# A change to a kernel

A Trainium2 kernel in raw Bass. Each change is traced through the code before it is run; then its result is given, and at the end why.

## The inputs

From the reference program:

~~~python
D_MODEL = 1024
BATCH = 1
SEQ = 512
DEPTH = 1
D_CONV = 1024
CONV_WIDTH = 31
RWKV_HEAD = 64
RWKV_HEADS = D_MODEL // RWKV_HEAD
D_RWKV = RWKV_HEADS * RWKV_HEAD
DECAY_LORA = 64
AAA_LORA = 64
TS_WIDTH = 3 * D_RWKV + DECAY_LORA + AAA_LORA
SPLITS = (D_CONV, 2 * D_CONV, 3 * D_CONV, 3 * D_CONV + TS_WIDTH, 3 * D_CONV + TS_WIDTH + D_RWKV, 3 * D_CONV + TS_WIDTH + D_RWKV + D_MODEL)
D_IN = 3 * D_CONV + TS_WIDTH + D_RWKV + 2 * D_MODEL
RWKV_SPLITS = (D_RWKV, 2 * D_RWKV, 3 * D_RWKV, 3 * D_RWKV + DECAY_LORA)
RMS_EPS = 1e-6
LN_EPS = 1e-5
GN_EPS = 64e-5
L2_EPS = 1e-12
DEPTH_2 = 2
CHUNK = 64
N_META = 16
Q_BLOCK = 128
N_A = max(1, DEPTH_2 // 2)
N_B = DEPTH_2 - N_A
N_HEADS = 8
A_HEAD_DIM = D_MODEL // N_HEADS
A_KV_HEADS = 2
IDX_HEADS = 8
IDX_DIM = 64
TOPK_MAX = 256
A_Q = N_HEADS * A_HEAD_DIM
A_KV = A_KV_HEADS * A_HEAD_DIM
A_IDXQ = IDX_HEADS * IDX_DIM
A_IN = A_Q + 2 * A_KV + A_IDXQ + IDX_DIM + IDX_HEADS
B_HEAD_DIM = D_MODEL // (2 * N_HEADS)
def setup_inputs(seed=0):
    out = dict(first_inputs(seed))
    for name, value in second_inputs(seed + 1).items():
        if name != "x":
            out[name + "_2"] = value
    return out
def setup_inputs(seed=0):
    import zlib
    import numpy as np
    out = dict(_drawn_inputs(seed))
    spreads = {}
    factors = {'ada_b': 3.27,
     'conv_b': 7.898,
     'conv_ln_b': 8.0,
     'rwkv_w2': 7.831,
     'rwkv_a0': 3.773,
     'rwkv_gn_b': 7.48,
     'qn_a_2': 5.697,
     'kn_a_2': 5.196,
     'lam_q1_2': 4.857,
     'lam_k1_2': 4.694,
     'lam_q2_2': 6.633,
     'conv_b_2': 4.414,
     'kn_b_2': 3.287,
     'qn_b_2': 3.739,
     'subln_b_2': 2.695}
    for name, (base, spread) in spreads.items():
        noise = np.random.default_rng([zlib.crc32(name.encode()), seed]).standard_normal(out[name].shape)
        drawn = base * np.exp(spread * noise) if base else spread * noise
        out[name] = __import__('jax').numpy.asarray(drawn.astype(out[name].dtype))
    for name, factor in factors.items():
        out[name] = (out[name] * factor).astype(out[name].dtype)
    return out
~~~

## The kernel

This version passes the check below. Parts that the changes do not touch are left out, as marked.

~~~python
from contextlib import ExitStack
from itertools import chain
import math
import numpy as np
import concourse.bass as bass
from concourse import mybir
F32 = mybir.dt.float32
F32R = mybir.dt.float32r
ALU = mybir.AluOpType
ACT = mybir.ActivationFunctionType
P = 128
S = 512
T = 528
HT = 264
LATE = 516
# ... lines 16 to 40 left out
    at = 0
# ... lines 42 to 53 left out
CI, CONE, CBLK, CPAIR, CLEV = 0, 128, 256, 384, 512
# ... lines 55 to 116 left out
SIGNALS = {
    "sums": "x_sum mod_sum table mean_sum var_sum stats_sum meta_sum res_a_sum ffn0_sum res_b_sum",
# ... lines 119 to 123 left out
    "b_sums": "lam_sum kb_sum vb_turned qb_sum ob_sum",
# ... lines 125 to 136 left out
    "act_b": "lam_exp kb_sq kb_log kb_rs Vb qb_sq qb_log qb_rs",
    "act_b_maps": "b_exp b_scaled b_PT_act b_o ob_sq ob_log ob_rs ob_hi",
    "lo_dve": "lo_dve gate_half ada_dve",
    "dve_start": "x_squares x_normed mod_half mod_part mod gsb gs hg h u",
    "dve_pair": "A R K To tap conv cols shift_zero low mix cs dd kk_max dd_gap cs_mid kk k_mod b_raw B rk "
                "Tt Mt To_first bv X XT Rp Ph gn_mean gn_g gn_b os",
    "dve_out": "y mm conv_add conv_sum mean conv_centred conv_sq conv_normed conv_gated y2 gated mixed m x2",
    "dve_norm": "n0 x3_squares stats_0 stats_1 stats_meta",
    "dve_a": "ki_raw wi qi score ka_raw round above equal ranks picked ka va qa_raw qa",
# ... lines 146 to 153 stand in the diff
}
SIGNAL_OF = {step: name for name, steps in SIGNALS.items() for step in steps.split()}
class Tally:
# ... lines 157 to 161 left out
    def up(self, step, *key):
        name = SIGNAL_OF[step]
        n = self.n[name] = self.n.get(name, 0) + 1
        assert not self.known or self.value[(step, *key)] == n, (step, key)
        assert self.known or (step, *key) not in self.value, (step, key)
        self.value[(step, *key)] = n
        return self.sems[name], 1
    def at(self, step, *key):
        assert not self.known or (step, *key) in self.value, (step, key)
        return self.sems[SIGNAL_OF[step]], self.value.get((step, *key), 1)
# ... lines 172 to 174 left out
    def wait_ge(self, sem, value):
        if self.seen.get(id(sem), 0) < value:
            self.seen[id(sem)] = value
            self.engine.wait_ge(sem, value)
# ... lines 179 to 181 left out
def build(nc, wall, xT, vecs, consts, onehot, relt, lora, metaT, outT, gdram, odram):
    ctx = ExitStack()
    with ctx:
        tally = Tally(lambda name: ctx.enter_context(nc.semaphore("s_" + name)))
# ... lines 186 to 194 stand in the diff
        s_raw = [ctx.enter_context(nc.semaphore(f"s_raw{i}")) for i in range(NRAW)]
        s_ada = [ctx.enter_context(nc.semaphore(f"s_ada{i}")) for i in range(16)]
        s_c, s_con, s_x, s_xb, s_tab, s_gd, s_lora, s_od, s_res, s_meta, s_tz, s_out = (
            ctx.enter_context(nc.semaphore(n)) for n in
            ("s_c", "s_con", "s_x", "s_xb", "s_tab", "s_gd", "s_lora", "s_od", "s_res", "s_meta", "s_tz", "s_out"))
        s_ol = [ctx.enter_context(nc.semaphore(n)) for n in ("s_ol0", "s_ol1")]
        cur = [0]
        def keep(name, cols, dt=F32, parts=P):
            t = sb(name, cur[0], cols, dt, parts)
            cur[0] += (cols * 4 + 31) // 32 * 32
            return t
        raw = [keep(f"raw{i}", SLOT) for i in range(NRAW)]
        whi = [keep(f"whi{i}", SLOT, F32R) for i in range(NSPL)]
        wlo = [keep(f"wlo{i}", SLOT, F32R) for i in range(NSPL)]
        vec = keep("vec", NV)
        con = keep("con", NC)
# ... lines 211 to 216 stand in the diff
        def col_of(name, j, n):
            return vec[:, VEC[name] + j:VEC[name] + j + n]
        def cst(first, n=128, parts=P):
            return con[0:parts, first:first + n]
        epscol = {x: con[:, CEPS + n:CEPS + n + 1] for n, x in enumerate(EPS)}
        ident, ones, blk = cst(CI), cst(CONE), cst(CBLK)
        omu, ka1, kk256 = own[:, 0:25], own[:, 25:33], own[:, 33:41]
        hhi = grid(sb("hhi", top, 8 * S, F32R), 8)
        hlo = grid(sb("hlo", top + 16384, 8 * S, F32R), 8)
        u = grid(sb("u", top + 32768, 8 * 542), 8)
        uv = u[:, :, 30:542]
        z1 = top + 32768 + 8 * 542 * 4
        xt = grid(sb("xt", z1, 8 * S), 8)
        sq0 = grid(sb("sq", z1 + 16384, 2 * S), 2)
        acc0 = sb("acc", z1 + 20480, S)
        rstd0 = sb("rstd", z1 + 22528, S)
        hg = grid(sb("hg", z1 + 24576, 2 * S), 2)
        sg = grid(sb("sg", z1 + 28672, 2 * S), 2)
        macc = sb("macc", z1 + 32768, S)
        oh = sb("oh", z1 + 40960, NG, F32, 32)
        rt = sb("rt", z1 + 40960 + NG * 4, 8, F32, 32)
        gsb = sb("gsb", z1 + 40960 + NG * 4 + 32, NG, F32, 8)
        shelf = [top + SLOT * 4 * n for n in range(8)], [z1 + 47104 + SLOT * 4 * n for n in range(8)]
        group_bank = (2, 7, 3, 6, 4, 5)
        early = [sb(f"early{g}{kp}", shelf[g % 2][4 * (g // 2) + kp], SLOT) for g, kp in EARLY]
        sc = small[:, 0:8]
        gs = small[:, 8:16]
        ca = [sb("ca0", z1, S), sb("ca1", z1 + 2048, S)]
        m = [z1 + 4096]
        def tmp(name, cols, parts=P):
            t = sb(name, m[0], cols, F32, parts)
            m[0] += cols * 4
# ... lines 249 to 301 left out
        x2 = grid(sb("x2", z1 + 20480, 8 * S), 8)
        assert HOFF - 2 * 8 * T * 4 >= z1 + 53248
        sq3, acc3 = grid(sb("sq_f", z1 + 44672, 2 * S), 2), grid(sb("acc_f", z1 + 48768, 2 * S), 2)
        rstd3 = sb("rstd_f", z1 + 52864, S)
        sqm = grid(sb("sqm", z1 + 54912, 128), 8)
        NOFF = HOFF - 2 * 8 * T * 4
        m = [top]
        def blockmem(name, cols, dt=F32, parts=P):
            t = sb(name, m[0], cols, dt, parts)
            m[0] += (cols * 4 + 31) // 32 * 32
            assert m[0] <= NOFF, name
            return t
        nhi, nlo = grid(sb("nhi", NOFF, 8 * T, F32R), 8), grid(sb("nlo", NOFF + 8 * T * 4, 8 * T, F32R), 8)
        sq = grid(blockmem("sq3", 2 * T), 2)
        acc, rstd = blockmem("acc3", 536), blockmem("rstd3", 536)
# ... lines 317 to 320 left out
        olo_a = grid(sb("olo_a", m[0], 8 * T, F32R), 8)
# ... lines 322 to 337 left out
        ohi_a = grid(sb("ohi_a", m[0] - 9 * T * 4, 8 * T, F32R), 8)
        sqh, vTb = acc, sq
# ... lines 340 to 349 left out
        olo_b = grid(sb("olo_b", m[0], 8 * T, F32R), 8)
        kB = grid(blockmem("kB", 8 * T), 8)
        Vb = grid(blockmem("Vb", 5 * 1024), 5)
        ohi_b = grid(sb("ohi_b", m[0], 8 * T, F32R), 8)
        qB = grid(blockmem("qB", 8 * T), 8)
        Lb = grid(blockmem("Lb", 6 * T), 6)
        PTb = [grid(blockmem("PTb", 5 * P), 5)]
# ... lines 357 to 362 stand in the diff
                return [(PS[:, b, 0:n], first, n)]
            return [(PS[:, b + p, 0:n // 2], first + p * n // 2, n // 2) for p in range(2)]
        def psv(n, b):
            return PS[:, b, 0:n] if n <= 512 else PS[:, b:b + 2, 0:n // 2]
# ... lines 367 to 370 left out
        def late_rows(i):
            return rows_of(i, T - LATE)
# ... lines 373 to 425 left out
        def tensor(e):
# ... lines 427 to 465 left out
            def x_sum():
                on.wait_ge(s_con, 16)
                on.wait_ge(*at("x_squares", 7))
                e.matmul(PS[:, 1, :], ones, acc0[:, :], start=True, stop=True).then_inc(*up("x_sum"))
# ... lines 470 to 513 left out
            def prep(j):
# ... lines 515 to 523 left out
                e.matmul(PS[:, b, :], blk, tB[:, :], start=True, stop=True).then_inc(*up("kk_sum", j))
# ... lines 525 to 528 left out
            def core(j):
# ... lines 530 to 593 left out
                e.matmul(PS[:, b, :], blk, rr[j % 2][:, :], start=True, stop=True).then_inc(*up("bonus", j))
# ... lines 595 to 640 left out
            def side(j):
# ... lines 642 to 658 left out
                e.matmul(PS[:, b, :], blk, oc[:, :], start=True, stop=True).then_inc(*up("oc_sum", j))
# ... lines 660 to 662 left out
                e.matmul(PS[:, b, :], blk, sqo[:, :], start=True, stop=True).then_inc(*up("gn_sum", j))
# ... lines 664 to 673 left out
            for j in range(8):
# ... lines 675 to 680 left out
                full("rwkv_out", yhi, ylo, halves(S, b), y_ready if j == 0 else None)
                if j == 5:
                    on.wait_ge(*at("oc", 7))
                    on.wait_ge(*at("conv_sum"))
                    e.matmul(PS[:, 6, :], ones, acc2[:, :], start=True, stop=True).then_inc(*up("mean_sum"))
            for j in range(8):
# ... lines 687 to 689 left out
                full("w_in", hhi, hlo, halves(S, b))
                if j == 2:
                    on.wait_ge(*at("conv_sq", 7))
                    e.matmul(PS[:, 7, :], ones, acc1[:, :], start=True, stop=True).then_inc(*up("var_sum"))
            for j in range(8):
                b = j % 4
                on.wait_ge(*(at("gsig", j + 4) if j < 4 else at("gated", j - 4)))
                full("conv_out", yhi, ylo, halves(S, b), (lambda k: on.wait_ge(*at("y2", k))) if j == 0 else None)
            for j in range(8):
                b = j % 4
                on.wait_ge(*(at("gated", j + 4) if j < 4 else at("x2", j - 4)))
                full("out", mhi, mlo, halves(S, b), (lambda k: on.wait_ge(*at("m", k))) if j == 0 else None)
# ... lines 702 to 723 left out
                while later:
                    later.pop(0)()
            def sums(src, n, b, mat):
# ... lines 727 to 732 stand in the diff
                flush()
                return b
# ... lines 735 to 743 stand in the diff
                    on.wait_ge(*at(name + "_squares", 7))
                    bank_free(6, (name + "_log",))
                    sums(acc, n, 6, ones).then_inc(*up(name + "_sum"))
                later.append(rest)
            def first_stats():
                on.wait_ge(*at("x3_squares", 7))
                bank_free(6, ("stats_log",), ("stats_1",))
                e.matmul(PS[:, 6, :], ones, acc3[:, 0, :], start=True, stop=True)
                e.matmul(PS[:, 7, :], ones, acc3[:, 1, :], start=True, stop=True).then_inc(*up("stats_sum"))
                on.wait_ge(*at("meta_sq"))
                bank_free(4, ("stats_meta",))
                for k in range(8):
                    q = e.matmul(PS[:, 5, 0:16], ones, sqm[:, k, :], start=(k == 0), stop=(k == 7))
                q.then_inc(*up("meta_sum"))
            later.append(first_stats)
            def steps_of(what, b, hi_, lo_, rhs=None, k0=0, n=T):
                for k, _ in enumerate(product(what, hi_, lo_, halves(n, b, T - n), rhs, k0=k0)):
# ... lines 761 to 770 left out
            def made_a():
# ... lines 772 to 785 left out
                for name, n in (("ka", 2), ("va", 2), ("qa", 8)):
                    for k in range(n):
                        b = banks[name, k] = pair_of_banks(("Vk", k) if name == "va" else (name + "_log", k))
                        yield from steps_of("a_in", b, nhi, nlo)
                        def norm(name=name, k=k, b=b):
# ... lines 791 to 793 left out
                            else:
                                on.wait_ge(*at(name + "_sq", k))
                                sums(sqh, T, b, ones).then_inc(*up(name + "_sum", k))
# ... lines 797 to 825 left out
            def attend_a():
# ... lines 827 to 842 left out
                def turn(n):
                    h, i = steps[n]
                    q0, nq, w = rows_of(i)
                    L = La[:, n % 3, :]
# ... lines 847 to 880 left out
            def residual(what, name, hi_, lo_, rhs, n, n_units=1, first=0):
                for j in range(8):
                    b = pair_of_banks((name, j))
                    for c in range(n_units):
                        full(what, hi_, lo_, halves(n, b, T - n), (lambda k: on.wait_ge(*at(rhs, k))) if j == 0 else None,
# ... lines 886 to 888 left out
            def ffn(layer, rhs):
                for j in range(22):
                    for n in range(2):
                        normed(f"up{layer}", ("U", layer, j, n), (lambda k: on.wait_ge(*at(rhs, k))) if j == n == 0 else None,
                               (T, LATE)[layer])
                residual(f"down{layer}", f"ffn{layer}", fhi[layer], flo[layer], f"f{layer}", (T, S)[layer], 3)
            residual("a_out", "res_a", ohi_a, olo_a, "oa", T, first=6)
            ffn(0, "res_a_n")
            on.wait_ge(*at("lam_pr"))
            bank_free(4, ("lam_exp",))
# ... lines 899 to 912 stand in the diff
                    yield from steps_of("b_kv", b, nhi, nlo)
                    def turn_vb(h=h, b=b):
                        on.wait_ge(*at("vb", h))
                        turn_v(vTb[:, h % 2, :], b).then_inc(*up("vb_turned", h))
                    later.append(turn_vb)
                    yield
                for j in range(8):
                    b = pair_of_banks(("res_b1", j))
                    yield from steps_of("b_out", b, ohi_b, olo_b, (lambda k: on.wait_ge(*at("ob", k))) if j == 0 else None, n=LATE)
                    yield
            def attend():
# ... lines 924 to 931 left out
                def scores(n, maps):
                    h, i = steps[n]
                    q0, nq, w = late_rows(i)
                    on.wait_ge(*at("qb", h))
                    on.wait_ge(*at("kb", h))
                    wide = w > 512
                    for s in maps:
                        scores_free((4, 5) if wide else (4 + s,), ("b_max", n, s))
                    m_ = HT if wide else 136 if w > 144 else min(w, 72)
                    for lo in range(0, w, m_):
                        hi_ = min(lo + m_, w)
                        for s in maps:
                            out = PS[0:nq, 4 + lo // HT, 0:HT] if wide else PS[0:nq, 4 + s, lo:hi_]
                            q = e.matmul(out, qB[rowsof[s], h, q0:q0 + nq], kB[rowsof[s], h, lo:hi_], start=True, stop=True)
                            if hi_ == w:
                                q.then_inc(*up("b_scores", n, s))
                def turn(n):
                    h, i = steps[n]
                    q0, nq, w = late_rows(i)
                    L = Lb[:, 2 * (n % 3), :]
                    whole, rem = w // P, w % P
                    b, c0 = rest_at(w)
                    on.wait_ge(*at("b_weights", n))
# ... lines 955 to 977 left out
                for n in range(N + 6):
# ... lines 979 to 985 left out
                    if wide:
                        scores(n, (1,))
                    yield
                    if 2 <= n <= N + 1:
# ... lines 990 to 998 stand in the diff
            residual("b_out", "res_b", ohi_b, olo_b, "ob", LATE, first=4)
            ffn(1, "res_b_n")
            flush()
            assert count.next == NU
        def scalar(e):
# ... lines 1004 to 1010 left out
            def act(out, src, func, **kw):
                if func in (ACT.Ln, ACT.Exp):
                    log_exp()
                elif func in (ACT.Sigmoid, ACT.Silu, ACT.Tanh):
                    table[0] = func
                return e.activation(out, src, func, **kw)
# ... lines 1017 to 1031 left out
            def power(dst, n, b, scale, eps, log, rsqrt):
                log_exp()
                dst = dst[:, T - n:T] if n > S else dst[:, 0:n]
                act(sv(dst, n), psv(n, b), ACT.Ln, scale=scale, bias=epscol[eps]).then_inc(*up(*log))
                on.wait_ge(*at(*log))
                act(dst, dst, ACT.Exp, scale=-0.5).then_inc(*up(*rsqrt))
            on.wait_ge(s_c, 16)
            act(sc, vec[:, VEC["c"]:VEC["c"] + 8], ACT.Silu).then_inc(*up("sc"))
            for k in range(8):
# ... lines 1041 to 1043 left out
                act(sq0[:, k % 2, :], xt[:, k, :], ACT.Square).then_inc(*up("x_sq", k))
# ... lines 1045 to 1100 left out
            def prep(j):
# ... lines 1102 to 1105 left out
                on.wait_ge(*at("cols"))
                on.wait_ge(*at("mix", j, 1))
                act(tB[:, :], kx[j % 2][:, :], ACT.Square, scale=kk256[:, j:j + 1]).then_inc(*up("kk_sq", j))
# ... lines 1109 to 1129 left out
            def core(j):
                def turned(name, dst, step):
                    on.wait_ge(*at("turned", name, j))
                    act(dst[:, :, :], by4(PS[:, banks[name, j], :]), ACT.Copy).then_inc(*up(step, j))
# ... lines 1134 to 1172 left out
            def side(j):
# ... lines 1174 to 1182 left out
                act(sqo[:, :], oc[:, :], ACT.Square).then_inc(*up("gn_sq", j))
# ... lines 1184 to 1204 left out
            def squares(*ks):
                for k in ks:
# ... lines 1207 to 1209 left out
                    act(t1b[:, k % 2, :], uv[:, k, :], ACT.Square).then_inc(*up("conv_square", k))
# ... lines 1211 to 1241 left out
            for j in range(8):
# ... lines 1243 to 1253 left out
                act(sq3[:, 0, :], x2[:, j, :], ACT.Square)
                act(sq3[:, 1, :], Hx[:, j, :], ACT.Square).then_inc(*up("x3_sq", j))
            act(sqm[:, :, :], H[:, :, 0:16], ACT.Square).then_inc(*up("meta_sq"))
# ... lines 1257 to 1262 left out
                flush()
            def head_norm(name, k, dst, b, scale, prior):
                flush()
# ... lines 1266 to 1271 stand in the diff
                    power(sqh, LATE, 4, scale, 1e-6, (name + "_log", k), (name + "_rs", k))
                later.append(rest)
            def norm_end(name, n):
                def rest():
                    on.wait_ge(*at(name + "_sum"))
# ... lines 1277 to 1294 left out
            def turned_v(dst, k, b):
                act(dst[:, 0:4, k * P:(k + 1) * P], grid(PS[:, b, :], 4), ACT.Copy)
                return act(dst[0:16, 4, k * P:(k + 1) * P], PS[0:16, b + 1, 0:P], ACT.Copy)
            def made_a():
# ... lines 1299 to 1310 left out
                for name, n in (("ka", 2), ("va", 2), ("qa", 8)):
                    for k in range(n):
# ... lines 1313 to 1318 left out
                        else:
# ... lines 1320 to 1323 left out
                            act(sqh[:, 0:T], (kT if name == "ka" else qall)[:, k, :], ACT.Square).then_inc(*up(name + "_sq", k))
                            def norm(name=name, k=k):
                                on.wait_ge(*at(name + "_sum", k))
# ... lines 1327 to 1392 left out
            def residual(what, name, gname, gj, n, n_units):
                c = T - n
                for j in range(8):
# ... lines 1396 to 1405 left out
                    act(sq[:, j % 2, c:], H[:, j, c:], ACT.Square).then_inc(*up(name + "_sq", j))
# ... lines 1407 to 1429 left out
            act(lam[:, 2:4], PS[:, 4, 0:2], ACT.Exp).then_inc(*up("lam_exp"))
            for h in range(7):
                normed()
                head_norm("qb", h, qB[:, h, T - LATE:], 4, 1.0 / 64, ("qb", h - 1) if h else None)
            passed()
            on.wait_ge(*at("unit", count.next - 1))
            for k in range(8):
                act(nhi[:, k, :], H[:, k, :], ACT.Copy, scale=col("kv_norm_g_2", k)).then_inc(*up("n2_hi", k))
                if k == 3:
                    head_norm("qb", 7, qB[:, 7, T - LATE:], 4, 1.0 / 64, ("qb", 6))
            def made_beside():
                for h in range(8):
# ... lines 1442 to 1447 stand in the diff
                        power(sqh, T, banks["kb", h], 1.0 / 64, 1e-6, ("kb_log", h), ("kb_rs", h))
                    later.append(norm_k)
                    yield
                    yield from steps_of(8, 3)
                    def turn_vb(h=h):
                        on.wait_ge(*at("vb_turned", h))
                        turned_v(Vb, h, banks["vb", h]).then_inc(*up("Vb", h))
# ... lines 1455 to 1459 left out
            def attend():
# ... lines 1461 to 1465 left out
                def scores(n):
                    h, i = steps[n]
                    q0, nq, w = late_rows(i)
                    on.wait_ge(*at("b_neg", n))
                    for s in range(2):
                        L = Lb[0:nq, 2 * (n % 3) + s, 0:w]
                        act(L, L, ACT.Exp, bias=cell(n, s, 1), accum_out=cell(n, s, 2)).then_inc(*up("b_exp", n, s))
                def weights(n):
                    h, i = steps[n]
                    q0, nq, w = late_rows(i)
                    L = Lb[0:nq, 2 * (n % 3), 0:w]
                    on.wait_ge(*at("b_inv", n))
# ... lines 1478 to 1491 left out
                def apply(n):
# ... lines 1493 to 1495 left out
                    if n % 5 == 0 and h > 2:
                        on.wait_ge(*at("ob", h - 3))
                    act(oTb[:, h % 3, q0:q0 + nq], PS[:, 7, 0:nq], ACT.Copy).then_inc(*up("b_o", n))
                    if n % 5 == 4:
# ... lines 1500 to 1505 stand in the diff
                        weights(n - 1)
                    yield
                    if 3 <= n <= N + 2:
# ... lines 1509 to 1515 left out
                    if n >= 8 and n % 5 == 3:
                        h = n // 5 - 1
                        on.wait_ge(*at("ob_sum", h))
                        power(sqb, LATE, 4, 1.0 / 128, 1e-6, ("ob_log", h), ("ob_rs", h))
                    if n >= 10 and n % 5 == 0:
                        h = n // 5 - 2
                        on.wait_ge(*at("ob_f", h))
                        act(ohi_b[:, h, T - LATE:], oTb[:, h % 3, T - LATE:], ACT.Copy).then_inc(*up("ob_hi", h))
# ... lines 1524 to 1526 left out
            residual(b_last, "res_b", "ln_ffn_g_2", 8, LATE, 1)
# ... lines 1528 to 1530 left out
        def vector(e):
# ... lines 1532 to 1546 left out
            def ahead(upto):
                for i in count.ahead(upto):
                    if units[i][0] == "ada":
                        gate_step(i)
                    elif LO[i] == "lo_dve":
                        w = slice(0, units[i][3] * P)
                        on.wait_ge(*at("hi", i))
                        e.tensor_tensor(wlo[slot[i]][:, w], room_of(i)[:, w], whi[slot[i]][:, w].bitcast(F32),
                                        ALU.subtract).then_inc(*up("lo_dve", i))
# ... lines 1556 to 1562 left out
            def accumulate(k, src, dst, name, first_free=None):
                if k == 0:
                    e.tensor_copy(dst, src).then_inc(*up(name, k))
                else:
                    on.wait_ge(*at(name, k - 1))
                    e.tensor_tensor(dst, dst, src, ALU.add).then_inc(*up(name, k))
# ... lines 1569 to 1581 left out
            def mod_end(g):
                on.wait_ge(*at("mod_sum", g))
                sums = PS[:, group_bank[g], 0:4]
                e.tensor_tensor(mod[:, 4 * g:4 * g + 4], sums, vec[:, VEC["ada_b"] + 4 * g:VEC["ada_b"] + 4 * g + 4],
                                ALU.add).then_inc(*up("mod", g))
            def h_half(r):
# ... lines 1588 to 1592 left out
                for k in range(4 * r, 4 * r + 4):
# ... lines 1594 to 1599 left out
                    e.tensor_tensor(hlo[:, k, :], hg[:, k % 2, :], hhi[:, k, :].bitcast(F32), ALU.subtract).then_inc(*up("h", k))
# ... lines 1601 to 1612 left out
                    part_of((k + 4) // 5)
            part_of(3)
            count.next = count.done = 16
            h_half(0)
# ... lines 1617 to 1622 stand in the diff
            def convolution():
                for j in range(8):
                    on.wait_ge(*at("u", j))
                    if j == 0:
# ... lines 1627 to 1657 left out
            def fill(j):
                for kind, p, n in fills(j):
# ... lines 1660 to 1662 left out
                    if kind in ("low", "mix"):
                        mu = 24 if kind == "low" else 8 * n + p
                        dst = lw if kind == "low" else (rr, kx, vx)[n][p % 2]
                        q = shifts.index((kind, p, n))
                        on.wait_ge(*at("cols"))
# ... lines 1668 to 1670 left out
                        e.scalar_tensor_tensor(dst[:, :], PS[:, k % 2, :], omu[:, mu:mu + 1], zs[q % 2][:, 0:S],
                                               ALU.mult, ALU.add).then_inc(*up(kind, p, n))
                    yield
            def prep(j):
# ... lines 1675 to 1687 left out
                e.tensor_tensor(dd[:, 16:24], dd[:, 0:8], dd[:, 8:16], ALU.subtract).then_inc(*up("dd_gap", j))
                on.wait_ge(*at("dd_gap", j))
                e.tensor_tensor(dd[:, 16:23], dd[:, 16:23], dd[:, 1:8], ALU.subtract)
                e.tensor_tensor(c3, c3, dd[:, 0:8].unsqueeze(2).broadcast_to([P, 8, C]), ALU.subtract).then_inc(*up("cs_mid", j))
# ... lines 1692 to 1720 left out
            def core(j):
# ... lines 1722 to 1727 left out
                def off(lev):
# ... lines 1729 to 1744 left out
                e.tensor_tensor(X[:, :, :], eye8, by8(PS[:, banks["XT", j], :]), ALU.subtract).then_inc(*up("X", j, 0))
                on.wait_ge(*at("To_crossed", j))
                e.tensor_tensor(by_bank(XT), eye2.unsqueeze(1).unsqueeze(1).broadcast_to([P, 2, 4, 64]),
                                crossed_banks([banks["To", j, r] for r in range(2)]), ALU.subtract).then_inc(*up("XT", j, 0))
# ... lines 1749 to 1752 left out
                for lev in range(1, 6):
# ... lines 1754 to 1756 left out
                    if lev < 5:
# ... lines 1758 to 1760 left out
                        e.tensor_tensor(by_bank(X), by_bank(X), crossed_banks([banks["X", j, lev, r] for r in range(2)]),
                                        ALU.subtract).then_inc(*up("X", j, lev))
                    on.wait_ge(*at("XT_sum", j, lev))
                    e.tensor_tensor(XT[:, :, :], XT[:, :, :], by8(PS[:, banks["XT", j, lev], :]),
                                    ALU.subtract).then_inc(*up("XT", j, lev))
# ... lines 1766 to 1799 left out
            def cut_rows():
                for k in range(8):
                    on.wait_ge(*at("y_hi", k))
                    e.tensor_tensor(ylo[:, k, :], keep8[:, k, :] if k < 7 else os_[:, :], yhi[:, k, :].bitcast(F32),
                                    ALU.subtract).then_inc(*up("y", k))
# ... lines 1805 to 1809 left out
            def norm_steps():
# ... lines 1811 to 1822 left out
                for k in range(8):
                    e.tensor_tensor(uv[:, k, :], uv[:, k, :], mean[:, :], ALU.subtract).then_inc(*up("conv_centred", k))
# ... lines 1825 to 1841 left out
            for j in range(8):
# ... lines 1843 to 1849 left out
                for k in {5: (0, 1, 2), 6: (3, 4), 7: (5, 6, 7)}.get(j, ()):
# ... lines 1851 to 1854 left out
                    e.tensor_tensor(ylo[:, k, :], uv[:, k, :], yhi[:, k, :].bitcast(F32), ALU.subtract).then_inc(*up("y2", k))
            for j in range(8):
# ... lines 1857 to 1863 left out
                e.tensor_tensor(mlo[:, j, :], mm[:, j, :], mhi[:, j, :].bitcast(F32), ALU.subtract).then_inc(*up("m", j))
            def operand_lo(k, gcol, name, c=0):
                e.scalar_tensor_tensor(nlo[:, k, c:], H[:, k, c:], gcol, nhi[:, k, c:].bitcast(F32), ALU.mult,
                                       ALU.subtract).then_inc(*up(name, k))
            def rest(j):
# ... lines 1869 to 1871 left out
                accumulate(j, sq3[:, :, :], acc3[:, :, :], "x3_squares")
# ... lines 1873 to 1894 left out
                b = a_pair()
                i = passed()
                flush()
                return b, i
# ... lines 1899 to 1907 stand in the diff
                later.append(end)
            def first_stats():
                on.wait_ge(*at("stats_sum"))
                e.tensor_scalar(rstd[:, 16:T], PS[:, 6, :], 1e-6 / 1024, 1e-12, ALU.mult, ALU.add).then_inc(*up("stats_0"))
# ... lines 1912 to 1925 left out
            def made_a():
# ... lines 1927 to 1944 left out
                for name, n in (("ka", 2), ("va", 2), ("qa", 8)):
                    for k in range(n):
# ... lines 1947 to 1951 left out
                        else:
                            dst = kT[:, k, :] if name == "ka" else qall[:, k, :]
                            evac(dst, b, i, name + "_raw", k)
                            def norm(name=name, k=k, dst=dst):
                                on.wait_ge(*at(name + "_rs", k))
                                e.scalar_tensor_tensor(dst, dst, col("kn_a_2") if name == "ka" else gq[:, 0:1], sqh[:, 0:T], ALU.mult,
# ... lines 1958 to 2025 left out
            def attend_a():
# ... lines 2027 to 2062 left out
                for n in range(N + 4):
# ... lines 2064 to 2072 left out
                    if n >= 4 and steps[n - 4][1] == 4:
                        h = steps[n - 4][0]
                        on.wait_ge(*at("oa_hi", h))
                        e.tensor_tensor(olo_a[:, h, :], qall[:, h, :], ohi_a[:, h, :].bitcast(F32),
                                        ALU.subtract).then_inc(*up("oa", h))
                    yield
            run(SELECT, a=attend_a(), s=nothing(), d=select(), r=rounds(), g=made_a())
            def residual(name, gname, gj, n, n_units, after=None):
                c0, last = T - n, n == S
                def rest(j):
                    on.wait_ge(*at(name + "_hi", j))
                    operand_lo(j, col(gname, gj + j), name + "_n", c0)
                    on.wait_ge(*at(name + "_sq", j))
# ... lines 2086 to 2098 left out
            def ffn(layer, gname=None, gj=0):
                c = 16 * layer
                for j in range(22):
                    for n in range(2):
# ... lines 2103 to 2107 left out
                        evac(U0[layer][n][:, 2 + T - (T, LATE)[layer]:2 + T], b, i, "U", layer, j, n, n=(T, LATE)[layer])
# ... lines 2109 to 2120 left out
                    e.tensor_tensor(flo[layer][:, j, c:], V2[1][:, c:], fhi[layer][:, j, c:].bitcast(F32),
                                    ALU.subtract).then_inc(*up(f"f{layer}", j))
# ... lines 2123 to 2125 left out
            pr, vl = lam[0:64, 0:2], VEC["lam"]
            e.tensor_tensor(pr, vec[0:64, vl:vl + 2], vec[0:64, vl + 2:vl + 4], ALU.mult).then_inc(*up("lam_pr"))
            on.wait_ge(*at("lam_exp"))
            e.tensor_tensor(lam[:, 4:5], lam[:, 3:4], lam[:, 2:3], ALU.subtract).then_inc(*up("lam_diff"))
            on.wait_ge(*at("lam_diff"))
            e.tensor_scalar(lam[:, 4:5], lam[:, 4:5], -LAM_INIT, None, ALU.add).then_inc(*up("lam"))
            for h in range(8):
# ... lines 2133 to 2135 left out
                if h < 7:
                    head_norm("qb", h, qB[:, h, T - LATE:], gq[:, 1:2], b, i)
            q7 = qB[:, 7, T - LATE:]
            evac(q7, b, i, "qb_raw", 7, n=LATE)
# ... lines 2140 to 2145 stand in the diff
            later.append(norm_q)
            def made_beside():
                for h in range(8):
                    b = a_pair()
                    yield from steps_of(8, 3)
                    i = count.take()
                    evac(kB[:, h, :], b, i, "kb_raw", h)
                    def norm_k(h=h):
                        on.wait_ge(*at("kb_rs", h))
                        e.scalar_tensor_tensor(kB[:, h, :], kB[:, h, :], col("kn_b_2"), sqh[:, 0:T], ALU.mult,
# ... lines 2156 to 2161 stand in the diff
                    i = count.take()
                    if h > 1:
                        on.wait_ge(*at("vb_turned", h - 2))
                    evac(vTb[:, h % 2, :], b, i, "vb", h)
                    ahead(i + 3)
                    yield
                for j in range(8):
# ... lines 2169 to 2172 left out
                    Hj = sv(H[:, j, T - LATE:], LATE)
                    e.tensor_tensor(Hj, psv(LATE, b), Hj, ALU.add).then_inc(*up("res_b1", j))
                    ahead(i + 3)
                    yield
            def attend():
# ... lines 2178 to 2182 left out
                def scores(n, s):
                    h, i = steps[n]
                    q0, nq, w = late_rows(i)
                    L = Lb[0:nq, 2 * (n % 3) + s, 0:w]
# ... lines 2187 to 2190 left out
                    e.tensor_tensor_reduce(sv(L, w), pv, sv(tz(h, i, T - LATE), w), 1.0, LOW, ALU.add, ALU.max,
                                           cells(n, 0)[:, s:s + 1]).then_inc(*up("b_max", n, s))
                    if s:
                        on.wait_ge(*at("b_max", n, 1))
                        e.tensor_scalar(cells(n, 1), cells(n, 0), -1.0, None, ALU.mult).then_inc(*up("b_neg", n))
                def inverse(n):
                    sums = cells(n, 2)
                    on.wait_ge(*at("b_exp", n, 1))
                    e.reciprocal(sums, sums).then_inc(*up("b_inv", n))
                    on.wait_ge(*at("b_inv", n))
                    e.tensor_tensor(sums[:, 1:2], sums[:, 1:2], lam[0:late_rows(steps[n][1])[1], 4:5], ALU.mult).then_inc(*up("b_lam", n))
                def weights(n):
                    h, i = steps[n]
                    q0, nq, w = late_rows(i)
                    L, sums = [Lb[0:nq, 2 * (n % 3) + s, 0:w] for s in range(2)], cells(n, 2)
                    on.wait_ge(*at("b_lam", n))
                    on.wait_ge(*at("b_scaled", n))
                    e.scalar_tensor_tensor(L[0], L[1], sums[:, 1:2], L[0], ALU.mult, ALU.add).then_inc(*up("b_weights", n))
                def turn(n):
# ... lines 2210 to 2221 left out
                    e.tensor_copy(pt[0:rem, whole, 0:nq], PS[0:rem, b, c0:c0 + nq]).then_inc(*up("b_PT", n))
                for n in range(N + 6):
                    wide = n < N and steps[n][1] == 3
                    if 1 <= n <= N:
# ... lines 2226 to 2231 stand in the diff
                    yield
                    if wide:
                        scores(n, 1)
# ... lines 2235 to 2239 left out
                    if n >= 9 and n % 5 == 4:
                        h = n // 5 - 1
                        on.wait_ge(*at("ob_rs", h))
                        e.scalar_tensor_tensor(oTb[:, h % 3, T - LATE:], oTb[:, h % 3, T - LATE:], gsub, sqb[:, T - LATE:T], ALU.mult,
                                               ALU.mult).then_inc(*up("ob_f", h))
                    if n >= 10 and n % 5 == 0:
                        h = n // 5 - 2
                        on.wait_ge(*at("ob_hi", h))
                        e.tensor_tensor(olo_b[:, h, T - LATE:], oTb[:, h % 3, T - LATE:], ohi_b[:, h, T - LATE:].bitcast(F32),
                                        ALU.subtract).then_inc(*up("ob", h))
# ... lines 2250 to 2253 left out
            residual("res_b", "ln_ffn_g_2", 8, LATE, 1, after=("res_b1",))
# ... lines 2255 to 2257 left out
        def gpsimd(e):
            on = Waits(e)
            count = Count()
            def ahead(upto):
                for i in count.ahead(upto):
                    if units[i][0] != "ada" and LO[i] == "lo_pool":
                        w = slice(0, units[i][3] * P)
                        on.wait_ge(*at("hi", i))
                        e.tensor_tensor(wlo[slot[i]][:, w], room_of(i)[:, w], whi[slot[i]][:, w].bitcast(F32),
                                        ALU.subtract).then_inc(*up("lo_pool", i))
# ... lines 2268 to 2334 left out
        def sync(e):
# ... lines 2336 to 2358 left out
            e.dma_start(con[:, :], consts).then_inc(s_con, 16)
# ... lines 2360 to 2393 left out
            on.wait_ge(*at("ffn0_squares", 7))
# ... lines 2395 to 2429 left out
def lay_out(x):
# ... lines 2431 to 2449 left out
    cols = lambda a: np.asarray(a).reshape(-1, P).T
# ... lines 2451 to 2456 left out
    lam = np.zeros((P, 4), np.float32)
# ... lines 2458 to 2479 left out
~~~

## The check

Each version is built for the chip and then run in the instruction-level simulator with its race detector on. The run must end, and the outputs must be finite and agree with the reference within bounds. A version can fail by a data race, a semaphore race, a deadlock, NaN or inf, wrong values, a read of memory that it has not written, or a refusal by the build. The simulator fills memory that was never written with NaN and refuses most reads of bytes that still belong to an earlier tile.

## Change 1, to the kernel above

~~~diff
--- before.py
+++ after.py
@@ -146,8 +146,8 @@
     "dve_a_maps": "a_max a_neg a_inv a_PT oa",
     "dve_rows": "res_a1 res_a res_a_n res_a_squares ffn0 ffn0_n ffn0_squares res_b1 res_b res_b_n res_b_squares ffn1 n2",
     "dve_ffn": "U_zero U tap1 taps f_gated f0 f1",
-    "dve_b": "lam_pr lam_diff lam kb_raw kb vb qb_raw qb",
-    "dve_b_maps": "b_max b_neg b_inv b_lam b_weights b_PT ob_f ob",
+    "dve_b": "lam_pr lam_diff lam kb_raw kb_lo kb vb qb_raw qb_lo qb",
+    "dve_b_maps": "b_max b_neg b_inv b_lam b_weights b_PT ob_lo ob_f ob",
     "lo_pool": "lo_pool",
     "pool_start": "u_zero",
     "pool_a": "TZ H_scaled mask_sum mask_neg mask bias",
@@ -186,9 +186,13 @@
         up, at = tally.up, tally.at
         base = 16512
         room = 229344
+        at_byte = {}
         def sb(name, off, cols, dt=F32, parts=P):
             assert base + off + cols * 4 <= room, (name, off + cols * 4)
+            at_byte[name] = off
             return nc.alloc_sbuf_tensor_at(name, [parts, cols], dt, offset=base + off)
+        def cut_of(name, cols):
+            return sb(name + "_cut", at_byte[name], cols, F32R)
         def grid(t, k):
             return t.rearrange("p (k n) -> p k n", k=k)
         PS = ctx.enter_context(nc.psum_tensor("PS", [P, 8, 512], F32))
@@ -211,6 +215,7 @@
         mod = keep("mod", 24)
         small = keep("small", 88)
         own = keep("own", 48)
+        onesr, blkr = keep("onesr", P, F32R), keep("blkr", P, F32R)
         top = cur[0]
         def col(name, j=0):
             return vec[:, VEC[name] + j:VEC[name] + j + 1]
@@ -357,6 +362,8 @@
         oTb = grid(blockmem("oT", 3 * T), 3)
         PTb.append(grid(blockmem("PTb2", 5 * P), 5))
         sqb = blockmem("sqb", 536)
+        sq_hi = ohi_b[:, 7, :]
+        sqh_lo, sqb_lo = cut_of("acc3", 536), cut_of("sqb", 536)
         stt_b, lam = small[:, 16:48], small[:, 48:56]
         def halves(n, b, first=0):
             if n <= 512:
@@ -727,6 +734,11 @@
                 for out, lo, w in halves(n, b, T - n):
                     q = e.matmul(out, mat, src[:, lo:lo + w], start=True, stop=True)
                 return q
+            def cut_sums(hi_, lo_, n, b, mat):
+                for out, lo, w in halves(n, b, T - n):
+                    e.matmul(out, mat[:, :], hi_[:, lo:lo + w], start=True, stop=False)
+                    q = e.matmul(out, mat[:, :], lo_[:, lo:lo + w], start=False, stop=True)
+                return q
             def normed(what, then, rhs=None, n=T):
                 b = pair_of_banks(then)
                 full(what, nhi, nlo, halves(n, b, T - n), rhs)
@@ -735,9 +747,9 @@
             def head_norm(name, k, mat):
                 flush()
                 def rest():
-                    on.wait_ge(*at(name + "_sq", k))
+                    on.wait_ge(*at(name + "_lo", k))
                     bank_free(4, (name + "_log", k))
-                    sums(sqh, LATE, 4, mat).then_inc(*up(name + "_sum", k))
+                    cut_sums(sq_hi, sqh_lo, LATE, 4, mat).then_inc(*up(name + "_sum", k))
                 later.append(rest)
             def norm_end(name, n):
                 def rest():
@@ -899,14 +911,14 @@
             e.matmul(PS[:, 4, 0:2], con[0:64, CONE:CONE + 128], lam[0:64, 0:2], start=True, stop=True).then_inc(*up("lam_sum"))
             for h in range(8):
                 normed("b_q", ("qb_raw", h), (lambda k: on.wait_ge(*at("ffn0_n", k))) if h == 0 else None, LATE)
-                head_norm("qb", h, blk)
+                head_norm("qb", h, blkr)
             def made_beside():
                 for h in range(8):
                     b = banks["kb", h] = pair_of_banks(("kb_log", h))
                     yield from steps_of("b_kv", b, nhi, nlo, (lambda k: on.wait_ge(*at("n2", k))) if h == 0 else None)
                     def norm_k(h=h, b=b):
-                        on.wait_ge(*at("kb_sq", h))
-                        sums(sqh, T, b, blk).then_inc(*up("kb_sum", h))
+                        on.wait_ge(*at("kb_lo", h))
+                        cut_sums(sq_hi, sqh_lo, T, b, blkr).then_inc(*up("kb_sum", h))
                     later.append(norm_k)
                     yield
                     b = banks["vb", h] = pair_of_banks(("Vb", h))
@@ -990,9 +1002,9 @@
                         turn(n - 2)
                     if n >= 8 and n % 5 == 3:
                         h = n // 5 - 1
-                        on.wait_ge(*at("ob_sq", h))
+                        on.wait_ge(*at("ob_lo", h))
                         scores_free((4, 5), ("ob_log", h))
-                        sums(sqb, LATE, 4, ones).then_inc(*up("ob_sum", h))
+                        cut_sums(olo_b[:, h, :], sqb_lo, LATE, 4, onesr).then_inc(*up("ob_sum", h))
                     yield
                 free2[4], free2[6] = [*free_s[4], *free_s[5]], [*free_t[0], *free_o[0]]
             run("g" * 16 + 8 * BESIDE + AFTER, a=attend(), g=made_beside())
@@ -1266,6 +1278,7 @@
                 on.wait_ge(*at(name + "_raw", k))
                 if prior:
                     on.wait_ge(*at(*prior))
+                act(sq_hi[:, T - LATE:T], dst, ACT.Square)
                 act(sqh[:, T - LATE:T], dst, ACT.Square).then_inc(*up(name + "_sq", k))
                 def rest():
                     on.wait_ge(*at(name + "_sum", k))
@@ -1442,6 +1455,7 @@
                     yield from steps_of(8, 3)
                     on.wait_ge(*at("kb_raw", h))
                     on.wait_ge(*(at("kb", h - 1) if h else at("qb", 7)))
+                    act(sq_hi, kB[:, h, :], ACT.Square)
                     act(sqh[:, 0:T], kB[:, h, :], ACT.Square).then_inc(*up("kb_sq", h))
                     def norm_k(h=h):
                         on.wait_ge(*at("kb_sum", h))
@@ -1500,6 +1514,7 @@
                         on.wait_ge(*at("b_o", n))
                         if h:
                             on.wait_ge(*at("ob_f", h - 1))
+                        act(olo_b[:, h, T - LATE:], oTb[:, h % 3, T - LATE:], ACT.Square)
                         act(sqb[:, T - LATE:T], oTb[:, h % 3, T - LATE:], ACT.Square).then_inc(*up("ob_sq", h))
                 for n in range(N + 6):
                     if 1 <= n <= N:
@@ -1617,6 +1632,9 @@
             ahead(17)
             h_half(1)
             vm, ve = VEC["rwkv_mu"], VEC["rwkv_k_a"]
+            on.wait_ge(s_con, 16)
+            e.tensor_copy(onesr[:, :], ones)
+            e.tensor_copy(blkr[:, :], blk)
             e.tensor_scalar(omu, vec[:, vm:vm + 25], -1.0, 1.0, ALU.mult, ALU.add)
             e.tensor_scalar(ka1, vec[:, ve:ve + 8], -1.0, 1.0, ALU.mult, ALU.add)
             e.tensor_scalar(kk256, vec[:, VEC["rwkv_k_k"]:VEC["rwkv_k_k"] + 8], 256.0, None, ALU.mult).then_inc(*up("cols"))
@@ -1899,9 +1917,14 @@
             def evac(dst, b, i, *name, n=T):
                 on.wait_ge(*at("unit", i))
                 e.tensor_tensor(sv(dst, n), psv(n, b), sv(rstd[:, T - n:T], n), ALU.mult).then_inc(*up(*name))
+            def squares_lo(name, k, n=LATE):
+                on.wait_ge(*at(name + "_sq", k))
+                e.tensor_tensor(sqh_lo[:, T - n:T], sqh[:, T - n:T], sq_hi[:, T - n:T].bitcast(F32),
+                                ALU.subtract).then_inc(*up(name + "_lo", k))
             def head_norm(name, k, dst, gcol, b, i):
                 flush()
                 evac(dst, b, i, name + "_raw", k, n=LATE)
+                squares_lo(name, k)
                 def end():
                     on.wait_ge(*at(name + "_rs", k))
                     e.scalar_tensor_tensor(dst, dst, gcol, sqh[:, T - LATE:T], ALU.mult, ALU.mult).then_inc(*up(name, k))
@@ -2140,6 +2163,8 @@
             for k in range(8):
                 on.wait_ge(*at("n2_hi", k))
                 operand_lo(k, col("kv_norm_g_2", k), "n2")
+                if k == 3:
+                    squares_lo("qb", 7)
             def norm_q():
                 on.wait_ge(*at("qb_rs", 7))
                 e.scalar_tensor_tensor(q7, q7, gq[:, 1:2], sqh[:, T - LATE:T], ALU.mult, ALU.mult).then_inc(*up("qb", 7))
@@ -2156,6 +2181,7 @@
                                                ALU.mult).then_inc(*up("kb", h))
                     later.append(norm_k)
                     ahead(i + 3)
+                    squares_lo("kb", h, T)
                     yield
                     b = a_pair()
                     yield from steps_of(8, 3)
@@ -2226,6 +2252,11 @@
                         inverse(n - 1)
                     if n < N:
                         scores(n, 0)
+                    if n >= 8 and n % 5 == 3:
+                        h = n // 5 - 1
+                        on.wait_ge(*at("ob_sq", h))
+                        e.tensor_tensor(sqb_lo[:, T - LATE:T], sqb[:, T - LATE:T], olo_b[:, h, T - LATE:].bitcast(F32),
+                                        ALU.subtract).then_inc(*up("ob_lo", h))
                     yield
                     if n < N and not wide:
                         scores(n, 1)
~~~

### Trace

1. The hunks in order.
   - SIGNALS gains `kb_lo`, `qb_lo` in `dve_b` and `ob_lo` in `dve_b_maps`.
   - `sb` records `at_byte`; `cut_of` makes an F32R tensor at the byte of an existing name.
   - `onesr`, `blkr` are kept, 128 F32R columns each.
   - `sq_hi = ohi_b[:, 7, :]`; `sqh_lo` lies on `acc3`, `sqb_lo` on `sqb`.
   - TensorE gets `cut_sums`; the qb, kb and ob sums use it in banks 4 and 5 or the kb pair and wait for `*_lo`.
   - ScalarE adds one Square before each existing one: into `sq_hi` (qb, kb) or `olo_b[:, h]` (ob).
   - VectorE copies `ones` and `blk` into the F32R constants, and adds `squares_lo` for qb, for qb 7 and for kb, plus an `ob_lo` subtraction.

2. Constants. `on.wait_ge(s_con, 16)` precedes `e.tensor_copy(onesr[:, :], ones)` and the `blkr` copy, so `con` is loaded. Their first readers are the qb sums for `blkr`, behind `qb_lo`, and the ob sums for `onesr`, behind `ob_lo`, much later increments on the same VectorE queue, which is strict FIFO; between them `cols` and many other VectorE increments are passed. Writer and reader use the same tensor. No unwritten read here.

3. Space. The two constants add 2 * 512 = 1024 bytes to `top`. `SLOT`, `NV`, `NRAW` and `HOFF` are left out, so the total cannot be formed; growth is small.

4. Semaphores. `qb_lo` is incremented for h = 0..6 inside `head_norm` after `qb_raw`, and for 7 in the `n2` loop at k = 3. ScalarE issues `head_norm("qb", 7, ...)` after `n2_hi` k = 3, and VectorE waits for `n2_hi` 3 before its `squares_lo`. ScalarE's head 7 waits, after its `flush()`, for `qb_raw` 7 and `qb` 6, both earlier on VectorE. VectorE then waits for `qb_sq` 7, which ScalarE reaches without `n2`. No cycle. The waits in `Tally` are exact positions of a single VectorE-written signal, so a second increment source does not arise.

5. `sqh_lo`. VectorE subtracts in place: `sqh_lo[...] = sqh[...] - sq_hi[...]`, where `sqh = acc` is `acc3` and the output covers exactly the input bytes. It waits for `*_sq`. TensorE reads it after `*_lo`; ScalarE `power` overwrites `sqh` after `*_sum`. For h = 0, n = LATE, columns 12..527; `halves(n, b, T - n)` reads from column 12. For kb, n = T and columns 0..527 are all written. This closes through `qb_lo` → `qb_sum` → `qb_log`.

6. The ob path. `olo_b` starts where `kB` starts, so `olo_b[:, h]` is `kB[:, h]`. ScalarE writes it after `b_o` of n % 5 == 4, the last unit of head h, and `b_o` follows the weights, which follow that head's scores. The next head reads `kB[:, h+1]`. First case h = 0 writes row 0; last case h = 7 writes row 7, after all scores of head 7. VectorE subtracts after `ob_sq`, TensorE reads after `ob_lo`, and the final `ob` overwrite waits through `ob_hi`, `ob_f`, `ob_rs`, `ob_sum`. Ordered.

7. Where does `sq_hi` lie? The lines are `ohi_b = grid(sb("ohi_b", m[0], 8 * T, F32R), 8)` followed at once by `qB = grid(blockmem("qB", 8 * T), 8)`. `sb` does not advance `m[0]`, so both start at the same byte. Row 7 is at offset 7 * 528 * 4 = 14784 in both. Thus `sq_hi` is `qB[:, 7, :]`.

8. Does that harm heads 0..6? For h = 0, row 7 of `qB` holds nothing yet; ScalarE writes squares, VectorE and TensorE read them. The next write of `sq_hi` for h = 1 waits for `qb` 0, which waits for `qb_rs` 0, hence after the sum. For h = 6, TensorE reads `sq_hi`; then VectorE writes `q7` by `evac`. The pass that makes `b, i` has a `flush()` in its printed tail, which runs `end` of head 6 with its wait for `qb_rs` 6. The loop head itself is left out, but that path orders the overwrite. These heads stand.

9. Head 7: `head_norm("qb", 7, qB[:, 7, T - LATE:], ...)`. After `qb_raw` 7 and `qb` 6 the queue holds:
   - `act(sq_hi[:, T - LATE:T], dst, ACT.Square)`
   - `act(sqh[:, T - LATE:T], dst, ACT.Square)`

   The first writes row 7, columns 12..527; `dst` is row 7, columns 12..527. The first instruction writes in place exactly the bytes that the second reads. Nothing stands between them: the first carries no `then_inc`, and no wait precedes the second. Can queue order cover it? The Trainium skill (VectorE page) reports a same-engine read-after-write with no semaphore as stale, including a ScalarE accumulator output read by the next op as `scale`. The code itself waits in this situation: `power` signals `log` after Ln and waits for it before Exp on the same `dst`; `accumulate` does likewise. So the read of `q7` is unordered against the write, on every schedule.

10. Values from the same alias. Even if in order, the second Square would see q squared and `sqh` would hold its fourth power, while `norm_q` multiplies the squared `q7`. Then `act(sq_hi, kB[:, h, :], ACT.Square)` for h = 0..7 rewrites all of `qB[:, 7, :]` with squares of k. `scores` of head 7 reads `qB[rowsof[s], 7, ...]` after `kb` 7, thus k squares in place of queries. On a chip that is finite but wrong for one head of eight.

11. Are the kb writes themselves races? At h = 0 ScalarE waits for `qb` 7, the last VectorE touch of row 7; later trips wait for `kb` h-1, past its sum. Head 7 scores wait for `kb` 7, which lies behind the last square. They are ordered but destructive.

12. Operand legality. ScalarE and VectorE write F32R tensors in SBUF, as `whi` and `wlo` already are; TensorE reads F32R on both sides in `cut_sums`. Start and stop flags form one group per output bank in sequence. Nothing is refused on the printed lines.

13. Weighing. Two faults come from one alias: an unordered ScalarE write and read of `q7` at query head 7, and destroyed head 7 queries. The race occurs first, before any kb trip and before the outputs are compared. With the race detector on, the forecast is a data race.

Verdict before the run: it fails with a data race (chance of passing: 4 in 100).

### Result

The version failed with a data race.

~~~text
RaceCondition: Single-core race (core 0)
READ(qB_200) without proper synchronization with prior op WRITE(ohi_b_199) which is Activation instruction #1038, but this READ is only synchronized with Activation instructions through #1037.
Prior Instruction I-19676 : ACT Activation wait:S[s_dve_b]>=25 out=[dt.float32r@ohi_b_199_set+3708:[[4224, 128], [1, 516]]] in=[dt.float32@qB_200_set+3708:[[4224, 128], [1, 516]], 0, 1, 0] func=ActivationFunctionType.Square 
Current Instruction I-19677 : ACT Activation out=[dt.float32@acc3_160_set+12:[[536, 128], [1, 516]]] in=[dt.float32@qB_200_set+3708:[[4224, 128], [1, 516]], 0, 1, 0] func=ActivationFunctionType.Square  update:S[s_act_b]++1
~~~

## Trying a fix

Steps 7, 9 and 10 found this fault. `ohi_b_199` and `qB_200` share offset 3708, 7 * 528 + 12; I-19676, #1038, writes the row that I-19677 then reads, synchronized only through #1037. A repair must supply other bytes, since a wait alone leaves the queries destroyed. The two rows of `sq3` can alternate with `vTb`.

~~~diff
--- before.py
+++ after.py
@@ -363,5 +363,5 @@
         PTb.append(grid(blockmem("PTb2", 5 * P), 5))
         sqb = blockmem("sqb", 536)
-        sq_hi = ohi_b[:, 7, :]
+        sq_hi = grid(cut_of("sq3", 2 * T), 2)
         sqh_lo, sqb_lo = cut_of("acc3", 536), cut_of("sqb", 536)
         stt_b, lam = small[:, 16:48], small[:, 48:56]
@@ -750,5 +750,5 @@
                     on.wait_ge(*at(name + "_lo", k))
                     bank_free(4, (name + "_log", k))
-                    cut_sums(sq_hi, sqh_lo, LATE, 4, mat).then_inc(*up(name + "_sum", k))
+                    cut_sums(sq_hi[:, k % 2, :], sqh_lo, LATE, 4, mat).then_inc(*up(name + "_sum", k))
                 later.append(rest)
             def norm_end(name, n):
@@ -919,5 +919,5 @@
                     def norm_k(h=h, b=b):
                         on.wait_ge(*at("kb_lo", h))
-                        cut_sums(sq_hi, sqh_lo, T, b, blkr).then_inc(*up("kb_sum", h))
+                        cut_sums(sq_hi[:, h % 2, :], sqh_lo, T, b, blkr).then_inc(*up("kb_sum", h))
                     later.append(norm_k)
                     yield
@@ -1279,5 +1279,5 @@
                 if prior:
                     on.wait_ge(*at(*prior))
-                act(sq_hi[:, T - LATE:T], dst, ACT.Square)
+                act(sq_hi[:, k % 2, T - LATE:T], dst, ACT.Square)
                 act(sqh[:, T - LATE:T], dst, ACT.Square).then_inc(*up(name + "_sq", k))
                 def rest():
@@ -1456,5 +1456,7 @@
                     on.wait_ge(*at("kb_raw", h))
                     on.wait_ge(*(at("kb", h - 1) if h else at("qb", 7)))
-                    act(sq_hi, kB[:, h, :], ACT.Square)
+                    if h > 1:
+                        on.wait_ge(*at("vb_turned", h - 2))
+                    act(sq_hi[:, h % 2, :], kB[:, h, :], ACT.Square)
                     act(sqh[:, 0:T], kB[:, h, :], ACT.Square).then_inc(*up("kb_sq", h))
                     def norm_k(h=h):
@@ -1920,5 +1922,5 @@
             def squares_lo(name, k, n=LATE):
                 on.wait_ge(*at(name + "_sq", k))
-                e.tensor_tensor(sqh_lo[:, T - n:T], sqh[:, T - n:T], sq_hi[:, T - n:T].bitcast(F32),
+                e.tensor_tensor(sqh_lo[:, T - n:T], sqh[:, T - n:T], sq_hi[:, k % 2, T - n:T].bitcast(F32),
                                 ALU.subtract).then_inc(*up(name + "_lo", k))
             def head_norm(name, k, dst, gcol, b, i):
@@ -2189,4 +2191,5 @@
                     if h > 1:
                         on.wait_ge(*at("vb_turned", h - 2))
+                    on.wait_ge(*at("kb_sum", h))
                     evac(vTb[:, h % 2, :], b, i, "vb", h)
                     ahead(i + 3)
~~~

The squares leave `qB` and take row `k % 2` of `sq3`, idle during the query heads. ScalarE waits for `vb_turned` h - 2 before reusing a row, and VectorE waits for `kb_sum` h before `vb` overwrites it. No byte is added. TensorE queues `norm_k` before `turn_vb`, so the new wait likely closes no cycle. The interleaving of `squares_lo` with `attend` rests on left-out lines and may still hide a deadlock or race. Chance of passing: 77 in 100.

The patched version passed the check.

The run confirms that moving the squares to `sq3` removes the race; the patched version was not run on a chip. The patch cures the fault and keeps the split sums. It gives up no part of the change, but adds a wait for `kb_sum` h before `vb`. The added wait for `kb_sum` h was not tested alone. Calling `sq3` idle during the query heads, and the order of the flushes, rested on left-out lines.

## Why change 1 failed

The deciding rule is the message's: queue order does not synchronise a same-engine read with the preceding write. Before the change these lines were safe because the Square only read `qB` row 7, and `ohi_b` was written later, at `ob_hi`.

A chip would be harmed (not run): whichever value the second Square reads, `q7` has been squared, and the key squares for h = 0 to 7 then overwrite the row before head 7's scores.

The trace in hindsight. Step 9 decided it, resting on the alias found in step 7; both hold. Step 8 leans on the left-out head of the query loop for head 6, and step 3 on left-out sizes. The result settles queue order: the detector does not accept it. The second fault, the destroyed head 7 queries of step 10, was not reached by the failing run but follows from the code. The patched version does not have it, because its query and key squares both go to `sq3`.

To carry over. When a change puts scratch data in a buffer through an existing name, compute which other names share its bytes and are live then, and check whether the instruction's own input is among them. An in-place write followed by another read on the same engine needs a wait or an explicit drain between them; where the read wants the old value, it needs other bytes or has to come before the write, which then waits for it.
